# A change to a kernel

A Trainium2 kernel in raw Bass. Each change is traced through the code before it is run; then its result is given, and at the end why.

## The inputs

From the reference program:

~~~python
D_MODEL = 1024
BATCH = 1
SEQ = 512
DEPTH = 2
DEC_BATCH = 8
DEC_SEQ = 1
PAST_LEN = 1024
PAGE_SIZE = 128
N_MIXERS = 2
N_NSA_LAYERS = (DEPTH + 1) // 2
N_SSM_LAYERS = DEPTH // 2
N_HEADS = 16
HEAD_DIM = 64
N_KV_HEADS = 4
GROUP = N_HEADS // N_KV_HEADS
CMP_BLOCK = 32
CMP_STRIDE = 16
CMP_RATIO = CMP_BLOCK // CMP_STRIDE
SEL_BLOCK = 64
TOP_N = 16
WINDOW = 512
Q_CHUNK = 64
ROPE_THETA = 10000.0
Q_W = N_HEADS * HEAD_DIM
KV_W = N_KV_HEADS * HEAD_DIM
IN_W = Q_W + 6 * KV_W + 3 * N_HEADS
SSM_GROUP = 16
SSM_GROUPS = D_MODEL // SSM_GROUP
SSM_STATE = 64
D_FF = 4 * D_MODEL
EPS = 1e-6
NEG = -1e30
FORCE = 1e9
kernel_name = 'nsa_s5_hybrid_decoder_step'
~~~

The reference program's inputs, by name, type and shape:

~~~text
x_prompt: float32 [1, 512, 1024]
x_sample: float32 [8, 1, 1024]
cache_kv_cmp: float32 [1, 80, 128, 2, 4, 64]
cache_kv_sel: float32 [1, 80, 128, 2, 4, 64]
cache_kv_win: float32 [1, 8, 512, 2, 4, 64]
state_ssm: float32 [1, 8, 2, 64, 64]
page_table: int32 [8, 8]
norm_g: float32 [2, 4, 1024]
mlp_w1: float32 [2, 1024, 4096]
mlp_w2: float32 [2, 4096, 1024]
nsa_w_in: float32 [1, 1024, 2608]
nsa_w_o: float32 [1, 1024, 1024]
nsa_cmp_w1: float32 [1, 2, 2048, 64]
nsa_cmp_w2: float32 [1, 2, 64, 64]
nsa_cmp_pe: float32 [1, 2, 32, 64]
s5_a_re: float32 [1, 64, 64]
s5_a_im: float32 [1, 64, 64]
s5_log_dt: float32 [1, 64]
s5_b_re: float32 [1, 64, 64, 16]
s5_b_im: float32 [1, 64, 64, 16]
s5_c_re: float32 [1, 64, 16, 64]
s5_c_im: float32 [1, 64, 16, 64]
s5_d: float32 [1, 1024]
s5_w_glu: float32 [1, 1024, 1024]
s5_b_glu: float32 [1, 1024]
~~~

## The kernel

This version passes the check below. Parts that the changes do not touch are left out, as marked.

~~~python
from contextlib import ExitStack, contextmanager
import numpy as np
import concourse.bass as bass
from concourse import mybir
F32 = mybir.dt.float32
I32 = mybir.dt.int32
ACT = mybir.ActivationFunctionType
ALU = mybir.AluOpType
AX = mybir.AxisListType
P = 128
D = 1024
SEQ = 512
NB = 8
T = SEQ + NB
HALF = T // 2
KD = D // P
QT = SEQ // P
DFF = 4 * D
KF = DFF // P
# ... lines 20 to 71 left out
class Core:
    def __init__(self, nc, ctx, dram):
        self.nc, self.ctx, self.dram, self.sems = nc, ctx, dram, []
        self.psum = ctx.enter_context(nc.psum_tensor("psum", [P, 8, 512], F32))
    def buf(self, name, shape, dt=F32, ctx=None):
# ... lines 77 to 93 left out
CK = 8
NG = 512
MF = D // P
# ... lines 97 to 99 left out
PASSES = 3
KC = CK // 2
def stage_out_mlp(c, layer, w_mix, x, y, places, first, tables):
    nc, ps = c.nc, c.psum
    A_FILLS = 2 * MF
    GROUPS_U = DFF // NG
    PAIRS = 2 * (GROUPS_U - 1)
    MOVED = PAIRS - 3
    NCHUNK = KF // CK
    STEPS = PASSES * NCHUNK
    LAST = MF - 2
# ... lines 111 to 119 left out
    filled, up_done, step_done, last_filled = (c.sem(f"{name}_{s}") for s in ("bank_filled", "up_product_done", "down_product_done", "last_bank_filled"))
# ... lines 121 to 123 left out
    p1_kept, down_joined, y_scaled = c.sem(f"{name}_down_product_kept"), c.sem(f"{name}_down_products_joined"), c.sem(f"{name}_y_scaled")
    squared, added, summed, rooted, recip, scaled, joined, h_squared, h_added = (
        {r: c.sem(f"{name}_{r}_{s}") for r in ("mix", "down")}
# ... lines 127 to 129 left out
    x_ready, h_taken, h_read = c.sem(f"{name}_x_ready"), c.sem(f"{name}_h_taken"), c.sem(f"{name}_h_read")
    h_recip = c.sem(f"{name}_h_recip")
    def cols(h):
        return slice(h * HALF, (h + 1) * HALF)
    def gain(which, k):
        at = (layer * 4 + which) * KD + k
        return c.g_cols[:, at:at + 1]
    hid = c.place(f"{name}_hidden", [P, KF, T], places["hidden"])
    w = [first_w, c.place(f"{name}_w1", [P, CK, NG], places["w1"])]
    temps = places["temps"]
    tmp = c.place(f"{name}_tmp", [P, 4, HALF], temps)
    sq, hsq, acc, hacc, rs, hrs = (c.place(f"{name}_{n}", [P, 2, HALF], temps + (4 + 2 * i) * HALF * 4)
                                   for i, n in enumerate(("sq", "hsq", "acc", "hacc", "rs", "hrs")))
    c.hacc = hacc
    ssm = Ssm(c, tables, joined["down"], h_squared["down"], y_scaled, rooted["down"])
# ... lines 145 to 149 left out
              x[:].rearrange("p k t -> p (k t)").rearrange("p (i k t) -> p i k t", i=4, k=KC)]
    p1_up, u2_up, u3_up, u4_up = sq[:, 0], hsq[:, 0], hsq[:, 1], hacc[:, 0]
    t_up = (hacc[:, 1], sq[:, 1], acc[:, 0], acc[:, 1])
# ... lines 153 to 160 stand in the diff
        return w[(3 + q // 2) % 2], at, NG // 2 + at
    def down_slot(d):
        at = d % 2 * (NG // 2)
# ... lines 164 to 166 left out
    def x_sum(q, i, k):
# ... lines 168 to 170 left out
            return late_t[0][:, i * KC + k]
        if i == 2:
            return late_t[1][:, k]
# ... lines 174 to 180 stand in the diff
            stored = 0
            tables.sp_steps(sp)
            for j in range(1, 2 + GROUPS_U):
                if 2 <= j < 5:
                    sp.wait_ge(filled, 8 * (j - 1))
                elif j >= 5:
# ... lines 187 to 190 left out
                if j == 1:
                    tables.sp_start(sp)
                    sp.dma_start(c.hT[:].rearrange("p k t -> p (k t)"), c.scratch_h).then_inc(c.h_back, 16)
                for n in range(2 * j - 4, 2 * j - 2) if j >= 2 else ():
                    b, half = divmod(n, 2)
                    rows = slice(0, WIN // 2) if half == 0 else slice(WIN // 2, WIN - 1)
# ... lines 197 to 201 left out
            for d in range(STEPS + NCHUNK):
# ... lines 203 to 206 left out
                elif d >= 4:
                    sp.wait_ge(step_done, 7 * (d - 4) + 5)
                    sp.wait_ge(w_sums, 4 * (PAIRS + d - 3))
                r, chunk = divmod(d, NCHUNK)
                wt, at, _ = down_slot(d)
                sp.dma_start(wt[:, :, at:at + 2 * P], down_w[:, chunk * CK:(chunk + 1) * CK, r * 2 * P:(r + 1) * 2 * P]).then_inc(d_landed[d % 4], 16)
                if 4 <= d < 4 + L:
                    tables.sp_spread_k(sp, d - 4)
            sp.wait_ge(step_done, 7 * STEPS)
            ssm.sp_states(sp)
# ... lines 217 to 223 stand in the diff
        def _(pe):
            def start_bank(n):
                if 8 <= n < A_FILLS + 8:
# ... lines 227 to 231 left out
            def product(n, s, k, src, kk, last):
                h, m = n % 8 // 4, n % 4
                if kk == 0:
                    start_bank(n)
                mm = nc.tensor.matmul(ps[:, n % 8, 0:HALF], w[s][:, k, m * P:(m + 1) * P], src[:, kk, cols(h)],
                                      start=(kk == 0), stop=(kk == last))
                if kk == last:
                    mm.then_inc(filled, 1)
            def sum_squares(r, h, n):
                pe.wait_ge(added[r], n)
                nc.tensor.matmul(ps[:, SUM_BANKS[r][h], 0:HALF], c.ones[:], acc[:, h], start=True, stop=True).then_inc(summed[r], 1)
            def sum_h_squares(h):
                pe.wait_ge(h_added["mix"], KD * (h + 1))
                nc.tensor.matmul(ps[:, H_BANKS[h], 0:HALF], c.ones[:], hacc[:, h], start=True, stop=True).then_inc(h_summed, 1)
# ... lines 246 to 265 left out
            for h in range(2):
                for k in range(KD):
                    pe.wait_ge(x_ready, h * KD + k + 1)
# ... lines 269 to 277 left out
            for q in range(PAIRS):
                wt, lo, hi = up_slot(q)
# ... lines 280 to 332 left out
            def first_use(r, e):
# ... lines 334 to 338 left out
                else:
                    pe.wait_ge(down_joined, 7 * (r - 1) + e)
            for st in range(STEPS):
                wt, lo, hi = down_slot(st)
# ... lines 343 to 351 left out
                elif fresh:
                    pe.wait_ge(p1_kept, r)
                part(B1, lambda k: wt[:, k, lo:lo + P], lambda k: hid[:, k0 + k, cols(0)], fresh, ends, step_done)
                if fresh:
                    first_use(r, 1)
                part(B2, lambda k: wt[:, KC + k, lo:lo + P], lambda k: hid[:, k0 + KC + k, cols(0)], fresh, ends, step_done)
# ... lines 358 to 370 left out
                part(B4, lambda k: wt[:, KC + k, hi:hi + P], lambda k: t[:, 3, k], fresh, ends, step_done)
                if fresh:
                    first_use(r, 6)
                part(B5, lambda k: s[:, 0, k], lambda k: t[:, 0, k], fresh, ends, step_done)
                pe.wait_ge(w_sums, ws + 4)
# ... lines 376 to 409 stand in the diff
            def square(r, n, src):
                if n >= 2:
                    act.wait_ge(added[r], n - 1)
                nc.scalar.activation(sq[:, n % 2], src, ACT.Square).then_inc(squared[r], 1)
# ... lines 414 to 416 left out
                square("mix", n, bank)
                nc.scalar.copy(y[:, n // 8 * 4 + n % 4, cols(n % 8 // 4)], bank).then_inc(mix_kept, 1)
            def square_y(n):
# ... lines 420 to 433 stand in the diff
            def relu(i, src):
                if i >= 4:
                    act.wait_ge(hid_done, i - 3)
                nc.scalar.activation(tmp[:, i % 4], src, ACT.Relu).then_inc(relued, 1)
            def hide(i, tile, h):
                act.wait_ge(relued, i + 1)
                nc.scalar.activation(hid[:, tile, cols(h)], tmp[:, i % 4], ACT.Square).then_inc(hid_done, 1)
# ... lines 441 to 445 left out
            root("mix", 0)
            keep_mix(13)
            feed("mix", 0, 0, 3)
            keep_mix(14)
            feed("mix", 0, 3, 5)
            keep_mix(15)
            feed("mix", 0, 5, 6)
            root("mix", 1)
            feed("mix", 0, 6, 8)
            feed("mix", 1, 0, 8)
# ... lines 456 to 461 left out
            for q in range(PAIRS):
# ... lines 463 to 467 left out
                for e in range(4):
# ... lines 469 to 473 left out
                    elif e == 3:
# ... lines 475 to 486 left out
            for r in range(PASSES):
                act.wait_ge(step_done, 7 * (NCHUNK * r + NCHUNK - 1) + 1)
                if r:
                    act.wait_ge(down_joined, 7 * (r - 1) + 2)
# ... lines 491 to 503 stand in the diff
            ve = nc.vector
            def add(r, n, h):
                dve.wait_ge(squared[r], n + 1)
                if n == (0, 4 if r == "mix" else 2)[h]:
                    ve.tensor_copy(acc[:, h], sq[:, n % 2]).then_inc(added[r], 1)
                else:
                    dve.wait_ge(added[r], n)
                    ve.tensor_add(acc[:, h], acc[:, h], sq[:, n % 2]).then_inc(added[r], 1)
            def add_mix(n):
                add("mix", n, n % 8 // 4)
            def add_down(n):
                add("down", n, n % 4 // 2)
            def inverse(r, h):
                dve.wait_ge(rooted[r], h + 1)
                ve.reciprocal(rs[:, h], rs[:, h]).then_inc(recip[r], 1)
                dve.wait_ge(recip[r], h + 1)
            def h_square_read(h):
                dve.wait_ge(h_summed, h + 1)
                ve.tensor_scalar(hrs[:, h], ps[:, H_BANKS[h], 0:HALF], EPS, None, ALU.add).then_inc(h_read, 1)
            def h_square_inverse(h):
                dve.wait_ge(h_read, h + 1)
                ve.reciprocal(hrs[:, h], hrs[:, h]).then_inc(h_recip, 1)
# ... lines 526 to 538 stand in the diff
                            ve.tensor_copy(hacc[:, h], hsq[:, k % 2]).then_inc(h_added[r], 1)
                        else:
                            dve.wait_ge(h_added[r], h * KD + k)
                            ve.tensor_add(hacc[:, h], hacc[:, h], hsq[:, k % 2]).then_inc(h_added[r], 1)
            def weight_sum(i, e):
                s = sums_of(i)
                wt, lo, hi = up_slot(i) if i < PAIRS else down_slot(i - PAIRS)
                a11, a12 = wt[:, 0:KC, lo:lo + P], wt[:, KC:CK, lo:lo + P]
                a21, a22 = wt[:, 0:KC, hi:hi + P], wt[:, KC:CK, hi:hi + P]
# ... lines 548 to 555 left out
                elif i >= PAIRS + 2:
# ... lines 557 to 559 left out
                elif e == 1:
                    ve.tensor_add(s[:, 0], a21, a22).then_inc(w_sums, 1)
                elif e == 2:
# ... lines 563 to 567 left out
            def first_x_sums(t, src, k0, sem):
                ve.tensor_sub(t[:, 0], src[:, k0:k0 + KC, cols(1)], src[:, k0:k0 + KC, cols(0)]).then_inc(sem, 1)
                ve.tensor_sub(t[:, 2], src[:, k0 + KC:k0 + CK, cols(1)], src[:, k0:k0 + KC, cols(1)]).then_inc(sem, 1)
            def next_x_sums(t, src, k0, sem, n):
                dve.wait_ge(sem, n + 1)
                ve.tensor_sub(t[:, 1], src[:, k0 + KC:k0 + CK, cols(1)], t[:, 0]).then_inc(sem, 1)
                dve.wait_ge(sem, n + 3)
                ve.tensor_sub(t[:, 3], src[:, k0 + KC:k0 + CK, cols(0)], t[:, 1]).then_inc(sem, 1)
# ... lines 576 to 607 left out
            dve.wait_ge(x_ready, 2 * KD)
# ... lines 609 to 643 left out
            for s in range(STEPS):
                r, chunk = divmod(s, NCHUNK)
                done = 7 * s
                def joined_product(dst, bank, kept, n, at):
                    dve.wait_ge(step_done, done + at)
                    if n:
                        dve.wait_ge(down_joined, 7 * r + n)
                    ve.tensor_add(dst, ps[:, bank, 0:HALF], kept).then_inc(down_joined, 1)
                def scale_y(n, after):
                    tile, h = y_tile(n)
                    dve.wait_ge(down_joined, after)
                    ve.tensor_mul(y[:, tile, cols(h)], y[:, tile, cols(h)], hrs[:, h]).then_inc(y_scaled, 1)
                ends = chunk == NCHUNK - 1
# ... lines 657 to 672 left out
                if ends:
                    joined_product(y[:, hi, cols(0)], B4, u3_down, 3, 5)
                    joined_product(y[:, hi, cols(1)], B5, u3_down, 4, 6)
                    joined_product(u4_down, B5, u2_down, 5, 6)
                    joined_product(y[:, lo, cols(1)], B3, u4_down, 6, 7)
                    for i, after in enumerate((1, 4, 5, 7)):
# ... lines 679 to 703 stand in the diff
            tables.pool(pool, lambda eng: eng.wait_ge(x_ready, 2 * KD), lambda eng: eng.wait_ge(step_done, 7 * STEPS))
            ssm.pool(pool)
def stage_glu_mlp(c, layer, w_mix, x, y, places, first, bias):
    nc, ps = c.nc, c.psum
    A_FILLS = 2 * MF
    GROUPS_U = DFF // NG
    PAIRS = 2 * (GROUPS_U - 1)
    NCHUNK = KF // CK
    STEPS = PASSES * NCHUNK
    LAST = MF - 2
# ... lines 714 to 719 left out
    filled, up_done, step_done, last_filled = (c.sem(f"{name}_{s}") for s in ("bank_filled", "up_product_done", "down_product_done", "last_bank_filled"))
# ... lines 721 to 724 left out
    p1_kept, down_joined, last_kept = c.sem(f"{name}_down_product_kept"), c.sem(f"{name}_down_products_joined"), c.sem(f"{name}_last_kept")
    squared, added, summed, rooted, recip, scaled, joined = (
        {r: c.sem(f"{name}_{r}_{s}") for r in ("mix", "down")}
        for s in ("squared", "added", "summed", "rooted", "recip", "scaled", "joined"))
    x_ready = c.sem(f"{name}_x_ready")
    h_squared, h_added, h_summed, h_rooted, h_recip = (
        c.sem(f"{name}_{s}") for s in ("h_squared", "h_added", "h_summed", "h_rooted", "h_recip"))
    y_turned, act_kept, rows_done, y_gained, y_written = (c.sem(f"{name}_y_{s}") for s in ("turned", "kept_act", "rows_done", "gained", "written"))
    def cols(h):
        return slice(h * HALF, (h + 1) * HALF)
    def tokens(buf, which):
        return buf[:].rearrange("p h t -> p (h t)")[:, which]
    def width(part):
        return PARTS[part].stop - PARTS[part].start
    def gain(which, k):
        at = (layer * 4 + which) * KD + k
        return c.g_cols[:, at:at + 1]
    hid = c.place(f"{name}_hidden", [P, KF, T], places["hidden"])
# ... lines 743 to 745 left out
    sq, hsq, acc, hacc, rs, hrs = (c.place(f"{name}_{n}", [P, 2, HALF], temps + (4 + 2 * i) * HALF * 4)
                                   for i, n in enumerate(("sq", "hsq", "acc", "hacc", "rs", "hrs")))
    sums = c.place(f"{name}_w_sums", [P, 2, 4, KC, P], places["sums"])
# ... lines 749 to 755 left out
    PARTS = [slice(HALF, T), slice(P, HALF), slice(0, P)]
    LAST_BANKS = [(0, 1), (2, 6), (4, 5)]
    SUM_BANKS = {"mix": (0, 4), "down": (7, 7, 7)}
    ROW_BANKS = {"h0": (3, 5), 3: (0, 1), 4: (3, 2), 2: (0, 1), 1: (3, 6), 0: (2, 4)}
    def up_slot(q):
        at = q % 2 * P
        return w[(3 + q // 2) % 2], at, NG // 2 + at
    def down_slot(d):
        at = d % 2 * (NG // 2)
# ... lines 765 to 768 left out
    with nc.Block() as block:
        @block.sync
        def _(sp):
# ... lines 772 to 779 left out
            for d in range(STEPS + NCHUNK):
# ... lines 781 to 788 left out
                wt, at, _ = down_slot(d)
                sp.dma_start(wt[:, :, at:at + 2 * P], down_w[:, chunk * CK:(chunk + 1) * CK, r * 2 * P:(r + 1) * 2 * P]).then_inc(d_landed[d % 4], 16)
# ... lines 791 to 794 left out
            for kk in range(2):
                sp.wait_ge(rows_done, kk + 1)
# ... lines 797 to 800 left out
        def _(pe):
# ... lines 802 to 814 left out
            def sum_squares(r, h, n):
                pe.wait_ge(added[r], n)
                nc.tensor.matmul(ps[:, SUM_BANKS[r][h], 0:HALF], c.ones[:], acc[:, h], start=True, stop=True).then_inc(summed[r], 1)
            def sum_h_squares(h, bank):
                pe.wait_ge(h_added, KD * (h + 1))
                nc.tensor.matmul(ps[:, bank, 0:HALF], c.ones[:], hacc[:, h], start=True, stop=True).then_inc(h_summed, 1)
# ... lines 821 to 839 left out
            for h in range(2):
                for k in range(KD):
                    pe.wait_ge(x_ready, h * KD + k + 1)
# ... lines 843 to 851 left out
            for q in range(PAIRS):
                wt, lo, hi = up_slot(q)
# ... lines 854 to 892 left out
            for st in range(STEPS):
                wt, lo, hi = down_slot(st)
# ... lines 895 to 929 left out
            def last_products(part, m, chunk):
                wt, lo, hi = down_slot(STEPS + chunk)
                at = (lo, hi)[m]
                for k in range(CK):
                    kk = chunk * CK + k
                    mm = nc.tensor.matmul(ps[:, LAST_BANKS[part][m], 0:width(part)], wt[:, k, at:at + P], hid[:, kk, PARTS[part]],
                                          start=(kk == 0), stop=(kk == KF - 1))
                if chunk == NCHUNK - 1:
                    mm.then_inc(last_filled, 1)
            def sum_part(part, n):
                pe.wait_ge(added["down"], n)
                nc.tensor.matmul(ps[:, SUM_BANKS["down"][part], 0:width(part)], c.ones[:], tokens(acc, PARTS[part]),
                                 start=True, stop=True).then_inc(summed["down"], 1)
# ... lines 943 to 950 left out
            pe.wait_ge(p1_kept, PASSES)
            for chunk in range(NCHUNK):
# ... lines 953 to 955 left out
                if chunk == 0:
                    pe.wait_ge(down_joined, 7 * (PASSES - 1) + 1)
                last_products(0, 1, chunk)
            pe.wait_ge(down_joined, 7 * PASSES)
# ... lines 960 to 966 left out
            for chunk in range(NCHUNK):
                last_products(2, 0, chunk)
                if chunk == 0:
                    pe.wait_ge(rooted["down"], 1)
                    sum_part(1, 2 * LAST + 4)
                if chunk == 1:
                    pe.wait_ge(joined["down"], KD)
# ... lines 974 to 978 left out
            for chunk in range(NCHUNK):
                last_products(2, 1, chunk)
                if chunk == 1:
                    pe.wait_ge(joined["down"], 2 * KD)
                    pe.wait_ge(act_kept, 4)
                    turn_rows(c.hT, ROW_BANKS[2], 2)
                if chunk == 2:
# ... lines 986 to 988 left out
                    pe.wait_ge(y_gained, LAST)
# ... lines 990 to 1001 left out
            nc.tensor.matmul(total, sq[:, 1, 0:P], c.ones[:, 0:NB], start=False, stop=True).then_inc(summed["down"], 1)
# ... lines 1003 to 1005 left out
        def _(act):
# ... lines 1007 to 1018 left out
            def square_last(part, m):
                n = 2 * (LAST + part) + m
                act.wait_ge(last_filled, 2 * part + m + 1)
                act.wait_ge(added["down"], n - 1)
                nc.scalar.activation(sq[:, n % 2, 0:width(part)], ps[:, LAST_BANKS[part][m], 0:width(part)], ACT.Square).then_inc(squared["down"], 1)
            def keep_last(part, m):
                square_last(part, m)
                nc.scalar.copy(y[:, LAST + m, PARTS[part]], ps[:, LAST_BANKS[part][m], 0:width(part)]).then_inc(last_kept, 1)
# ... lines 1027 to 1029 left out
            def root_down(part):
                act.wait_ge(summed["down"], part + 1)
                nc.scalar.activation(tokens(rs, PARTS[part]), ps[:, SUM_BANKS["down"][part], 0:width(part)], ACT.Sqrt,
                                     bias=c.eps[:]).then_inc(rooted["down"], 1)
# ... lines 1034 to 1040 left out
            def root(r, h):
                act.wait_ge(summed[r], h + 1)
                nc.scalar.activation(rs[:, h], ps[:, SUM_BANKS[r][h], 0:HALF], ACT.Sqrt, bias=c.eps[:]).then_inc(rooted[r], 1)
# ... lines 1044 to 1046 left out
            def feed(h, k0, k1):
                for k in range(k0, k1):
                    act.wait_ge(joined["mix"], h * KD + k + 1)
                    nc.scalar.mul(x[:, k, cols(h)], c.hT[:, k, cols(h)], gain(2, k)).then_inc(x_ready, 1)
                    if h * KD + k >= 2:
                        act.wait_ge(h_added, h * KD + k - 1)
                    nc.scalar.activation(hsq[:, k % 2], c.hT[:, k, cols(h)], ACT.Square).then_inc(h_squared, 1)
# ... lines 1054 to 1111 left out
        def _(dve):
# ... lines 1113 to 1125 left out
            def add_down(n):
                add("down", n, n % 4 // 2)
            def inverse(r, h):
                dve.wait_ge(rooted[r], h + 1)
                ve.reciprocal(rs[:, h], rs[:, h]).then_inc(recip[r], 1)
                dve.wait_ge(recip[r], h + 1)
# ... lines 1132 to 1135 left out
            def join(r, h, s0, s1):
                for s in range(s0, s1):
                    if s < KD:
                        ve.scalar_tensor_tensor(y[:, s, cols(h)], y[:, s, cols(h)], gain(1, s), rs[:, h],
                                                ALU.mult, ALU.mult).then_inc(scaled[r], 1)
                    if 1 <= s <= KD:
                        k = s - 1
                        dve.wait_ge(scaled[r], h * KD + k + 1)
                        ve.tensor_add(c.hT[:, k, cols(h)], c.hT[:, k, cols(h)], y[:, k, cols(h)]).then_inc(joined[r], 1)
                    if s >= 3:
                        k = s - 3
                        dve.wait_ge(h_squared, h * KD + k + 1)
                        if k == 0:
                            ve.tensor_copy(hacc[:, h], hsq[:, k % 2]).then_inc(h_added, 1)
                        else:
                            dve.wait_ge(h_added, h * KD + k)
                            ve.tensor_add(hacc[:, h], hacc[:, h], hsq[:, k % 2]).then_inc(h_added, 1)
            def add_last(part, m):
                n = 2 * (LAST + part) + m
                dve.wait_ge(squared["down"], n + 1)
                dve.wait_ge(added["down"], n)
                ve.tensor_add(tokens(acc, PARTS[part]), tokens(acc, PARTS[part]), sq[:, n % 2, 0:width(part)]).then_inc(added["down"], 1)
            def join_last(part):
                where, factor = PARTS[part], tokens(rs, PARTS[part])
# ... lines 1160 to 1169 left out
                        dve.wait_ge(scaled["down"], part * KD + tile)
                        ve.tensor_add(c.hT[:, tile - 1, where], c.hT[:, tile - 1, where], y[:, tile - 1, where]).then_inc(joined["down"], 1)
# ... lines 1172 to 1188 left out
            def weight_sums(i, half):
                s = sums[:, i % 2]
                wt, lo, hi = up_slot(i) if i < PAIRS else down_slot(i - PAIRS)
# ... lines 1192 to 1315 left out
def stage_project(c):
    nc, ps = c.nc, c.psum
# ... lines 1318 to 1323 left out
    squared, rooted, inverse, diag_made, spread, rs_kept = (c.sem(f"x_{n}") for n in ("squared", "rooted", "inverse", "diag_made", "spread", "rs_kept"))
# ... lines 1325 to 1345 left out
    with ExitStack() as mine:
# ... lines 1347 to 1354 left out
        rs = old[:, 0:T]
# ... lines 1356 to 1375 left out
        with nc.Block() as block:
# ... lines 1377 to 1429 left out
            def _(pe):
# ... lines 1431 to 1442 left out
                for i in range(2 * (QT + 1)):
                    t, kk = i // 2, i % 2
# ... lines 1445 to 1543 left out
            def _(act):
                act.wait_ge(preset, 2)
                for i in range(2 * (QT + 1)):
                    t, kk = i // 2, i % 2
# ... lines 1548 to 1579 left out
            def _(dve):
# ... lines 1581 to 1592 left out
                for i in range(2 * (QT + 1)):
                    t, kk = i // 2, i % 2
# ... lines 1595 to 1718 left out
def stage_compress(c, cache):
    nc, ps = c.nc, c.psum
# ... lines 1721 to 1724 left out
    turned, kept, summed = c.sem("cmp_turned"), [c.sem("cmp_kept_dve"), c.sem("cmp_kept_act")], c.sem("cmp_summed")
    shifted, added, gelued = c.sem("cmp_shifted"), c.sem("cmp_added"), c.sem("cmp_gelued")
# ... lines 1727 to 1729 left out
    with ExitStack() as mine:
        xt = c.buf("cmp_xt", [P, 2, STRIDE, 2 * P], ctx=mine)
        PE0 = 2 * NSUBP
        bias = c.buf("cmp_bias", [P, 2, 2], ctx=mine)
# ... lines 1734 to 1938 left out
def stage_prompt_attention(c, cache):
    nc, ps = c.nc, c.psum
    NU = NH // 2 * 2 * QT
    LAG, LAG_PV = 4, 6
    PR = 5
# ... lines 1944 to 1948 left out
    scored, lowered, exped, recip = (c.sem(f"att_{x}") for x in ("scored", "lowered", "exped", "recip"))
    scaled, turned = ([c.sem(f"att_{x}_{par}") for par in ("even", "odd")] for x in ("scaled", "turned"))
    kept = [c.sem(f"att_kept_{half}") for half in ("first", "second")]
    o_filled, o_kept = c.sem("att_o_filled"), c.sem("att_o_kept")
    with ExitStack() as mine:
# ... lines 1954 to 1979 left out
        with nc.Block() as block:
# ... lines 1981 to 2148 left out
            def _(act):
# ... lines 2150 to 2164 left out
                for n in range(NU + LAG_PV + 1):
                    if LAG <= n < NU + LAG:
                        keep_second(n - LAG)
                    if n < NU:
                        hp, kind, i = unit(n)
                        w = (i + 1) * P
                        for par in range(2):
                            act.wait_ge(lowered, 2 * n + par + 1)
                            nc.scalar.activation(pr[:, n % PR, par, 0:w], pr[:, n % PR, par, 0:w], ACT.Exp, scale=-1.0,
                                                 bias=low[:, n % PR, par:par + 1], accum_out=tot[:, n % PR, par:par + 1]).then_inc(exped, 1)
# ... lines 2175 to 2234 left out
    nc, ps = c.nc, c.psum
# ... lines 2236 to 2243 left out
        for which, src in enumerate((c.qT, c.qrT)):
# ... lines 2245 to 2254 left out
        for which in range(2):
# ... lines 2256 to 2265 left out
class SampleCache:
    PARTS = (2, 0, 1)
# ... lines 2268 to 2272 left out
        self.k_landed = [[[c.sem(f"sa_k_landed_{j}_{part}_{e}") for e in ("sp", "pool")] for part in range(3)] for j in range(2)]
# ... lines 2274 to 2284 left out
        at = 16 * {(0, 1): 0, (1, 2): 1, (1, 0): 2, (1, 1): 3}[j, part] + 4 * q
        return self.more[:, at:at + 4]
    def v_slots(self, b, n):
        region, at = divmod(b * NC_S + 4 * n, 16)
# ... lines 2289 to 2296 left out
        at = b * NPAGE + j
# ... lines 2298 to 2335 left out
def stage_sample_attention(c, cache):
    nc, ps = c.nc, c.psum
    PARTS = cache.PARTS
# ... lines 2339 to 2637 left out
class SsmTables:
    def __init__(self, c):
        nc = c.nc
        self.c, at = c, c.place
# ... lines 2642 to 2667 left out
        self.gain = at("sd_gain", [P, D], 124416)
# ... lines 2669 to 2685 left out
    def sp_start(self, sp):
# ... lines 2687 to 2696 left out
        sp.dma_start(self.gain[:], norm.to_broadcast([P, D])).then_inc(self.b_loaded, 16)
# ... lines 2698 to 2727 left out
        at = (L - 1 - t) * CH
# ... lines 2729 to 2737 left out
        c, nc, ps = self.c, self.c.nc, self.c.psum
# ... lines 2739 to 2745 left out
        c, nc, ps = self.c, self.c.nc, self.c.psum
# ... lines 2747 to 2776 left out
        nc, ps = self.c.nc, self.c.psum
# ... lines 2778 to 2788 left out
        nc, ps = self.c.nc, self.c.psum
# ... lines 2790 to 2796 left out
        nc, ps = self.c.nc, self.c.psum
# ... lines 2798 to 2809 left out
        c, ve = self.c, self.c.nc.vector
# ... lines 2811 to 2892 left out
        c, ve = self.c, self.c.nc.gpsimd
# ... lines 2894 to 2975 left out
class Ssm:
    def __init__(self, c, tables, joined, h_squared, y_scaled, rooted):
        at = c.place
        self.c, self.tables, self.joined, self.h_squared, self.y_scaled, self.rooted = c, tables, joined, h_squared, y_scaled, rooted
        self.state_in, self.state_turned, self.state_kept, self.cleared, self.strip_ready = (c.sem(f"ss_{x}") for x in ("state_in", "state_turned", "state_kept", "cleared", "strip_ready"))
        self.h_added, self.h_summed, self.h_rooted, self.h_masked, self.x_turned = (c.sem(f"ss_{x}") for x in ("h_added", "h_summed", "h_rooted", "h_masked", "x_turned"))
# ... lines 2982 to 2985 left out
        self.h_late, self.h_ready, self.fin_kept = c.sem("ss_h_late"), c.sem("ss_h_ready"), c.sem("ss_last_kept")
        self.hxs = c.vt_all[:].rearrange("p k i q x -> p k (i q x)")[:, :, 0:2 * QK * (YCOLS + 1)].rearrange("p k (i q x) -> p k i q x", i=2, q=QK)
        self.ut = at("ut", [P, G, XCOLS], 0)
        self.tz = at("tz", [P, G, LC], 53248)
# ... lines 2990 to 2996 stand in the diff
        self.rs = at("ss_rs", [P, NCH + 2 * NB], 148480)
        self.h0 = at("ss_h0", [P, 2, GP, NB], 148992)
# ... lines 2999 to 3023 left out
    def pe(self, pe):
        c, nc, ps, ut, z, tz = self.c, self.c.nc, self.c.psum, self.ut, self.z, self.tz
        U = 0
        Z = (2, 4, 2, 6, 4, 2, 6, 6)
        S = (6, 4, 2, 6, 4, 2, 6, 6)
        Y = (0, 0, 0, 2, 0, 2, 0, 2)
# ... lines 3030 to 3042 stand in the diff
                    pe.wait_ge(self.z_kept, 2 * n - 1 + b)
                for t in range(4):
                    nc.tensor.transpose(ps[0:NCH, U + b, t * P:(t + 1) * P], tokens[:, b * 4 + t], c.ident[:])
                edge = slice(0, P) if b == 0 else slice(3 * P, 4 * P)
                nc.tensor.matmul(ps[NCH:YCOLS, U + b, edge], c.hT[:, k, SEQ:T], c.ident[:], start=True, stop=True,
                                 tile_position=(0, NCH)).then_inc(self.x_turned, 1)
        def turn_z(k):
# ... lines 3050 to 3052 left out
            elif k == 2:
                pe.wait_ge(self.ut_kept, 1)
            elif k == 7:
# ... lines 3056 to 3060 left out
        def sum_squares():
            pe.wait_ge(self.strip_ready, 1)
            pe.wait_ge(self.h_ready, 1)
            tokens = c.hacc[:].rearrange("p h t -> p (h t)")
            for t in range(L):
                nc.tensor.matmul(ps[:, 6, 0:NCH], self.strip[:, (L - 1 - t) * CH:(L - 1 - t) * CH + P],
                                 tokens[:, 0:SEQ].rearrange("p (n t) -> p t n", t=L)[:, t], start=(t == 0), stop=(t == L - 1))
            for i, t in enumerate((L - 1, 0)):
                mm = nc.tensor.matmul(ps[:, 6, NCH + i * NB:NCH + (i + 1) * NB], self.strip[:, (L - 1 - t) * CH:(L - 1 - t) * CH + P],
                                      tokens[:, SEQ:T], start=True, stop=True)
            mm.then_inc(self.h_summed, 1)
# ... lines 3072 to 3174 left out
        for k in range(4, KD):
# ... lines 3176 to 3181 left out
            elif k == 6:
# ... lines 3183 to 3185 left out
    def act(self, act):
        c, nc, ps = self.c, self.c.nc, self.c.psum
        def keep_z(k, b):
            act.wait_ge(self.x_turned, 2 * self.turns.index(k) + b + 1)
            if k >= 4 and b == 0:
                act.wait_ge(self.z_turned, (6, 8, 2, 4)[k - 4])
# ... lines 3192 to 3201 stand in the diff
            for w in range(2 if k < KD - 1 else 1):
                act.wait_ge(self.y_done, 2 * k + w + 1)
                nc.scalar.copy(self.yz[0:YCOLS, k % 2, :, :, w].rearrange("p t q c -> p q t c"),
                               ps[0:YCOLS, (0, 0, 0, 2, 0, 2, 0, 2)[k] + w, :].rearrange("p (q t c) -> p q t c", q=QK, c=CH)).then_inc(self.y_kept, 1)
        def gelu(k):
            y = c.xT[:, k, 0:SEQ].rearrange("p (n t) -> p t n", t=L)
            for b in range(2):
                act.wait_ge(self.y_turned, 2 * k + b + 1)
                out = ps[:, 4 + b, 0:4 * YCOLS].rearrange("p (t x) -> p t x", t=4)
                if b == 0:
                    nc.scalar.activation(c.xT[:, k, SEQ:T], out[:, 0, 0:NB], ACT.Gelu_apprx_tanh)
# ... lines 3213 to 3221 left out
        nc.scalar.mul(rows[:, :, 0], c.rho[:], 0.0)
# ... lines 3223 to 3242 left out
        nc.scalar.activation(self.rs[:], ps[:, 6, 0:NCH + 2 * NB], ACT.Sqrt, bias=c.eps[:]).then_inc(self.h_rooted, 1)
# ... lines 3244 to 3258 left out
    def dve_clear(self, dve):
        dve.wait_ge(self.y_scaled, 2 * (MF - 2) + 2)
        self.c.nc.vector.memset(self.c.psum[NCH:YCOLS, 0:2, :], 0.0).then_inc(self.cleared, 1)
    def dve(self, dve):
        c, nc, ps, rot, rs = self.c, self.c.nc, self.c.psum, self.c.rot, self.rs
        t2, xs = self.t2, self.xs
        Z = (2, 4, 2, 6, 4, 2, 6, 6)
        S = (6, 4, 2, 6, 4, 2, 6, 6)
        def four(x):
            return x.rearrange("p (q s) -> p q s", q=QK)
        def keep_ut(k):
# ... lines 3270 to 3274 left out
            nc.vector.tensor_mul(u[:, :, 0:NB].rearrange("p (b g) x -> p b g x", b=2), src[:, :, :, NCH:],
                                 rs[:, YCOLS:].unsqueeze(1).unsqueeze(1).to_broadcast([P, 2, 4, NB])).then_inc(self.ut_kept, 1)
# ... lines 3277 to 3290 left out
        def scan(k):
# ... lines 3292 to 3301 left out
            dve.wait_ge(self.x_mixed, 6 * k + 6)
            for i in range(2):
                ins = nc.vector.tensor_tensor_scan(self.gs[:, k % 2, i, :], self.rt[:, k], packed[:, i], 0.0, ALU.mult, ALU.add)
# ... lines 3305 to 3317 stand in the diff
        nc.vector.reciprocal(rs[:], rs[:]).then_inc(self.h_masked, 1)
        dve.wait_ge(self.h_masked, 3)
        for i in range(2):
            at = slice(NCH + i * NB, NCH + (i + 1) * NB)
            nc.vector.tensor_scalar(rs[:, at], rs[:, at], self.mask[:, i:i + 1], None, ALU.mult).then_inc(self.h_masked, 1)
# ... lines 3323 to 3335 left out
    def pool(self, pool):
        c, nc, rot, gs, b2, h0, xs = self.c, self.c.nc, self.c.rot, self.gs, self.b2, self.h0, self.xs
        ve = nc.gpsimd
        link = Chain(c, pool, "ss_pool_link")
        def four(x):
# ... lines 3341 to 3349 stand in the diff
        pool.wait_ge(self.state_kept, 1)
        ta, tb = (gs[:, 0, i].rearrange("p (q b) -> p q b", b=NB) for i in range(2))
        def wide(i):
# ... lines 3353 to 3359 left out
        for k in range(KD):
            qs, g, h = slice(k * QK, (k + 1) * QK), gs[:, k % 2], self.hx(k)
# ... lines 3362 to 3385 left out
        c.cols = c.buf("cols", [P, KD])
        c.g_cols = c.buf("g_cols", [P, 8 * KD])
        c.ones = c.buf("ones", [P, P])
        c.eps = c.buf("eps", [P, 1])
        c.hT = c.buf("hT", [P, KD, T])
# ... lines 3391 to 3435 left out
~~~

## The check

Each version is built for the chip and then run in the instruction-level simulator with its race detector on. The run must end, and the outputs must be finite and agree with the reference within bounds. A version can fail by a data race, a semaphore race, a deadlock, NaN or inf, wrong values, a read of memory that it has not written, or a refusal by the build. The simulator fills memory that was never written with NaN and refuses most reads of bytes that still belong to an earlier tile.

## Change 1, to the kernel above

~~~diff
--- before.py
+++ after.py
@@ -153,8 +153,9 @@
     p1_down, u2_down, u3_down, u4_down = hsq[:, 0], hsq[:, 1], hacc[:, 0], hacc[:, 1]
     U1, U2, U7, U6, U4, U5, U3 = 0, 1, 2, 3, 0, 1, 2
     B1, B2, B7, B6, B4, B5, B3 = 0, 1, 2, 6, 4, 5, 3
-    LAST_BANKS = {(0, 0): 0, (0, 1): 1, (1, 0): 2, (1, 1): 6}
-    SUM_BANKS = {"mix": (0, 4), "down": (7, 4)}
+    RUNS = [slice(HALF, T), slice(P, HALF), slice(0, P)]
+    LAST_BANKS = [(0, 1), (3, 5), (2, 6)]
+    SUM_BANKS = {"mix": (0, 4), "down": (7, 7, 4)}
     H_BANKS = (5, 0)
     def up_slot(q):
         at = q % 2 * P
@@ -174,7 +175,11 @@
         return late_t[2][:, k] if k < KC - 1 else late_t[3][:, 0]
     def y_tile(n):
         r, i = divmod(n, 4)
-        return 2 * r + ((0, 1, 1, 0) if r < PASSES else (0, 1, 0, 1))[i], i // 2
+        return 2 * r + (0, 1, 1, 0)[i], i // 2
+    def of_run(buf, run):
+        return buf[:].rearrange("p h t -> p (h t)")[:, RUNS[run]]
+    def width(run):
+        return RUNS[run].stop - RUNS[run].start
     with nc.Block() as block:
         @block.sync
         def _(sp):
@@ -217,7 +222,7 @@
             for i, (k0, k1) in enumerate(((0, 3), (3, 7), (7, 8))):
                 sp.wait_ge(h_taken, 1 + i)
                 tables.sp_vt_in(sp, k0, k1)
-            sp.wait_ge(last_filled, 4)
+            sp.wait_ge(last_filled, 6)
             ssm.sp(sp)
             sp.wait_ge(win_moved, 16 * 2 * NB)
         @block.tensor
@@ -376,34 +381,41 @@
                 if fresh:
                     first_use(r, 7)
                 part(B3, lambda k: s[:, 3, k], lambda k: hid[:, k0 + KC + k, cols(1)], fresh, ends, step_done)
-            def last_product(h, m, chunk, k):
+            def last_products(run, m, chunk):
                 wt, lo, hi = down_slot(STEPS + chunk)
                 at = (lo, hi)[m]
-                kk = chunk * CK + k
-                mm = nc.tensor.matmul(ps[:, LAST_BANKS[h, m], 0:HALF], wt[:, k, at:at + P], hid[:, kk, cols(h)],
-                                      start=(kk == 0), stop=(kk == KF - 1))
-                if kk == KF - 1:
+                for k in range(CK):
+                    kk = chunk * CK + k
+                    mm = nc.tensor.matmul(ps[:, LAST_BANKS[run][m], 0:width(run)], wt[:, k, at:at + P], hid[:, kk, RUNS[run]],
+                                          start=(kk == 0), stop=(kk == KF - 1))
+                if chunk == NCHUNK - 1:
                     mm.then_inc(last_filled, 1)
-                return mm
+                elif run == 2 and m == 1:
+                    mm.then_inc(h_taken, 1)
+            def sum_run(run):
+                pe.wait_ge(added["down"], 2 * (LAST + run) + 2)
+                nc.tensor.matmul(ps[:, SUM_BANKS["down"][run], 0:width(run)], c.ones[:], of_run(acc, run), start=True, stop=True).then_inc(summed["down"], 1)
             pe.wait_ge(p1_kept, PASSES)
             for chunk in range(NCHUNK):
                 d = STEPS + chunk
                 pe.wait_ge(d_landed[d % 4], 16 * (d // 4 + 1))
-                for m in range(2):
-                    if chunk == 0 and m == 1:
-                        pe.wait_ge(down_joined, 7 * (PASSES - 1) + 1)
-                    for k in range(CK):
-                        last_product(0, m, chunk, k)
+                last_products(0, 0, chunk)
+                if chunk == 0:
+                    pe.wait_ge(down_joined, 7 * (PASSES - 1) + 1)
+                last_products(0, 1, chunk)
             pe.wait_ge(down_joined, 7 * PASSES)
             for m in range(2):
                 for chunk in range(NCHUNK):
-                    for k in range(CK):
-                        mm = last_product(1, m, chunk, k)
-                    if m == 1 and chunk < NCHUNK - 1:
-                        mm.then_inc(h_taken, 1)
+                    last_products(1, m, chunk)
                     if m == 0 and chunk == 0:
-                        sum_squares("down", 0, 2 * MF - 2)
-            sum_squares("down", 1, 2 * MF)
+                        sum_run(0)
+            for chunk in range(NCHUNK):
+                for m in range(2):
+                    last_products(2, m, chunk)
+                if chunk == 0:
+                    pe.wait_ge(rooted["down"], 1)
+                    sum_run(1)
+            sum_run(2)
             ssm.pe(pe)
         @block.scalar
         def _(act):
@@ -420,14 +432,27 @@
                 tile, h = y_tile(n)
                 act.wait_ge(y_scaled, n + 1)
                 square("down", n, y[:, tile, cols(h)])
+            def square_last(run, m):
+                n = 2 * (LAST + run) + m
+                act.wait_ge(y_scaled, n + 1)
+                act.wait_ge(added["down"], n - 1)
+                nc.scalar.activation(sq[:, n % 2, 0:width(run)], y[:, LAST + m, RUNS[run]], ACT.Square).then_inc(squared["down"], 1)
+            def root_run(run):
+                act.wait_ge(summed["down"], run + 1)
+                nc.scalar.activation(of_run(rs, run), ps[:, SUM_BANKS["down"][run], 0:width(run)], ACT.Sqrt, bias=c.eps[:]).then_inc(rooted["down"], 1)
+            def square_run(run):
+                for k in range(KD):
+                    act.wait_ge(joined["down"], run * KD + k + 1)
+                    if run * KD + k >= 2:
+                        act.wait_ge(h_added["down"], run * KD + k - 1)
+                    nc.scalar.activation(hsq[:, k % 2, 0:width(run)], c.hT[:, k, RUNS[run]], ACT.Square).then_inc(h_squared["down"], 1)
             def root(r, h):
                 act.wait_ge(summed[r], h + 1)
                 nc.scalar.activation(rs[:, h], ps[:, SUM_BANKS[r][h], 0:HALF], ACT.Sqrt, bias=c.eps[:]).then_inc(rooted[r], 1)
             def feed(r, h, k0, k1):
                 for k in range(k0, k1):
                     act.wait_ge(joined[r], h * KD + k + 1)
-                    if r == "mix":
-                        nc.scalar.mul(x[:, k, cols(h)], c.hT[:, k, cols(h)], gain(2, k)).then_inc(x_ready, 1)
+                    nc.scalar.mul(x[:, k, cols(h)], c.hT[:, k, cols(h)], gain(2, k)).then_inc(x_ready, 1)
                     if h * KD + k >= 2:
                         act.wait_ge(h_added[r], h * KD + k - 1)
                     nc.scalar.activation(hsq[:, k % 2], c.hT[:, k, cols(h)], ACT.Square).then_inc(h_squared[r], 1)
@@ -491,13 +516,12 @@
                 nc.scalar.copy(p1_down, ps[:, B1, 0:HALF]).then_inc(p1_kept, 1)
                 for i in range(4):
                     square_y(4 * r + i)
-            square_y(2 * LAST)
-            square_y(2 * LAST + 1)
-            root("down", 0)
-            feed("down", 0, 0, 8)
-            square_y(2 * LAST + 2)
-            square_y(2 * LAST + 3)
-            root("down", 1)
+            for run in range(3):
+                for m in range(2):
+                    square_last(run, m)
+                root_run(run)
+                if run < 2:
+                    square_run(run)
             ssm.act(act)
         @block.vector
         def _(dve):
@@ -526,13 +550,13 @@
             def join(r, h, s0, s1):
                 for s in range(s0, s1):
                     if s < KD:
-                        ve.scalar_tensor_tensor(y[:, s, cols(h)], y[:, s, cols(h)], gain(1 if r == "mix" else 3, s), rs[:, h],
+                        ve.scalar_tensor_tensor(y[:, s, cols(h)], y[:, s, cols(h)], gain(1, s), rs[:, h],
                                                 ALU.mult, ALU.mult).then_inc(scaled[r], 1)
                     if 1 <= s <= KD:
                         k = s - 1
                         dve.wait_ge(scaled[r], h * KD + k + 1)
                         ve.tensor_add(c.hT[:, k, cols(h)], c.hT[:, k, cols(h)], y[:, k, cols(h)]).then_inc(joined[r], 1)
-                    if s >= 3 and (r, h) != ("down", 1):
+                    if s >= 3:
                         k = s - 3
                         dve.wait_ge(h_squared[r], h * KD + k + 1)
                         if k == 0:
@@ -679,25 +703,42 @@
                         scale_y(4 * r + i, 7 * r + after)
                     for i in range(4):
                         add_down(4 * r + i)
-            def keep_last(h, m):
-                dve.wait_ge(last_filled, 2 * h + m + 1)
-                ve.tensor_mul(y[:, LAST + m, cols(h)], ps[:, LAST_BANKS[h, m], 0:HALF], hrs[:, h]).then_inc(y_scaled, 1)
+            def keep_last(run, m):
+                dve.wait_ge(last_filled, 2 * run + m + 1)
+                ve.tensor_mul(y[:, LAST + m, RUNS[run]], ps[:, LAST_BANKS[run][m], 0:width(run)], of_run(hrs, run)).then_inc(y_scaled, 1)
+            def add_last(run, m):
+                n = 2 * (LAST + run) + m
+                dve.wait_ge(squared["down"], n + 1)
+                dve.wait_ge(added["down"], n)
+                ve.tensor_add(of_run(acc, run), of_run(acc, run), sq[:, n % 2, 0:width(run)]).then_inc(added["down"], 1)
+            def join_run(run):
+                factor, sums, where = of_run(rs, run), of_run(hacc, run), RUNS[run]
+                dve.wait_ge(rooted["down"], run + 1)
+                ve.reciprocal(factor, factor).then_inc(recip["down"], 1)
+                dve.wait_ge(recip["down"], run + 1)
+                dve.wait_ge(y_scaled, 2 * (LAST + run) + 2)
+                for s in range(KD + (3 if run < 2 else 1)):
+                    if s < KD:
+                        ve.scalar_tensor_tensor(y[:, s, where], y[:, s, where], gain(3, s), factor, ALU.mult, ALU.mult).then_inc(scaled["down"], 1)
+                    if 1 <= s <= KD:
+                        dve.wait_ge(scaled["down"], run * KD + s)
+                        ve.tensor_add(c.hT[:, s - 1, where], c.hT[:, s - 1, where], y[:, s - 1, where]).then_inc(joined["down"], 1)
+                    if s >= 3 and run < 2:
+                        k = s - 3
+                        dve.wait_ge(h_squared["down"], run * KD + k + 1)
+                        if k:
+                            dve.wait_ge(h_added["down"], run * KD + k)
+                            ve.tensor_add(sums, sums, hsq[:, k % 2, 0:width(run)]).then_inc(h_added["down"], 1)
+                        else:
+                            ve.tensor_copy(sums, hsq[:, k % 2, 0:width(run)]).then_inc(h_added["down"], 1)
             dve.wait_ge(down_joined, 7 * PASSES)
-            keep_last(0, 0)
-            keep_last(0, 1)
-            for n in (2 * LAST, 2 * LAST + 1):
-                add_down(n)
-            inverse("down", 0)
-            dve.wait_ge(y_scaled, 2 * LAST + 2)
-            join("down", 0, 0, KD + 3)
-            keep_last(1, 0)
-            add_down(2 * LAST + 2)
-            ssm.dve_clear(dve)
-            keep_last(1, 1)
-            add_down(2 * LAST + 3)
-            inverse("down", 1)
-            dve.wait_ge(y_scaled, 2 * LAST + 4)
-            join("down", 1, 0, KD + 1)
+            for run in range(3):
+                for m in range(2):
+                    keep_last(run, m)
+                    add_last(run, m)
+                if run == 1:
+                    ssm.dve_clear(dve)
+                join_run(run)
             ssm.dve(dve)
         @block.gpsimd
         def _(pool):
@@ -2990,7 +3031,7 @@
         z, early_y = at("ss_z", [P, 2, 8, L, CH], 118784), at("ss_z_more", [P, 2, 8, L, CH], 153984)
         self.z = [z[:, 0], z[:, 1], early_y[:, 0], early_y[:, 1], early_y[:, 0], early_y[:, 1], z[:, 0], z[:, 1]]
         self.turns = (0, 1, 2, 3, 6, 7, 4, 5)
-        self.squares = at("ss_squares", [P, 6, HALF], 103744)
+        self.squares = at("ss_squares", [P, 6, P], 103744)
         self.srow = at("ss_state_rows", [GP, 2 * NB, P], 143360)
         self.gs = at("ss_g", [P, 2, 2, QK * NCH], 143360)
         self.b2 = at("ss_b2", [P, QK * NCH], 147456)
@@ -3030,13 +3071,13 @@
         TURN = 4
         def turn_states():
             pe.wait_ge(self.state_in, 16)
-            pe.wait_ge(self.rooted, 1)
+            pe.wait_ge(self.rooted, 2)
             for r in range(2 * NB):
                 mm = nc.tensor.transpose(ps[:, 7, r * GP:(r + 1) * GP], self.srow[:, r, :], c.ident[0:GP, 0:GP])
             mm.then_inc(self.state_turned, 1)
         def turn_u(k):
             n = self.turns.index(k)
-            pe.wait_ge(self.joined, KD + k + 1)
+            pe.wait_ge(self.joined, 2 * KD + k + 1)
             tokens = c.hT[:, k, 0:SEQ].rearrange("p (n t) -> p t n", t=L)
             for b in range(2):
                 if n >= 1:
@@ -3192,10 +3233,10 @@
             nc.scalar.copy(self.z[k][0:YCOLS, :, b * 4:b * 4 + 4].rearrange("p g t c -> p t g c"),
                            ps[0:YCOLS, b, :].rearrange("p (t g c) -> p t g c", t=4, c=CH)).then_inc(self.z_kept, 1)
         def square(k):
-            act.wait_ge(self.joined, KD + k + 1)
+            act.wait_ge(self.joined, 2 * KD + k + 1)
             if k >= 6:
                 act.wait_ge(self.h_added, 1)
-            nc.scalar.activation(self.squares[:, k % 6], c.hT[:, k, HALF:], ACT.Square).then_inc(self.h_squared, 1)
+            nc.scalar.activation(self.squares[:, k % 6], c.hT[:, k, 0:P], ACT.Square).then_inc(self.h_squared, 1)
         def keep_y(k):
             if k >= 2:
                 act.wait_ge(self.y_turned, 2 * k - 2)
@@ -3305,13 +3346,13 @@
             ins.then_inc(self.scanned, 1)
         late = self.squares[:, 5]
         for n, k in enumerate((6, 7)):
-            dve.wait_ge(self.h_squared, KD + k + 1)
+            dve.wait_ge(self.h_squared, 2 * KD + k + 1)
             if n:
                 dve.wait_ge(self.h_late, n)
             nc.vector.tensor_add(late, late, self.squares[:, k % 6]).then_inc(self.h_late, 1)
         dve.wait_ge(self.h_added, 4)
         dve.wait_ge(self.h_late, 2)
-        nc.vector.tensor_add(c.hacc[:, 1], c.hacc[:, 1], late).then_inc(self.h_ready, 1)
+        nc.vector.tensor_add(c.hacc[:, 0, 0:P], c.hacc[:, 0, 0:P], late).then_inc(self.h_ready, 1)
         for i, at in enumerate((P - CH, 0)):
             nc.vector.tensor_reduce(self.mask[:, i:i + 1], c.ident[:, at:at + CH], AX.X, ALU.add).then_inc(self.h_masked, 1)
         dve.wait_ge(self.h_rooted, 1)
@@ -3341,9 +3382,9 @@
             return x.rearrange("p (q s) -> p q s", q=QK)
         link(ve.memset(self.strip[:], 0.0))
         ve.memset(self.strip[:, (L - 1) * CH:L * CH], 1.0 / D).then_inc(self.strip_ready, 1)
-        hacc = c.hacc[:, 1]
+        hacc = c.hacc[:, 0, 0:P]
         for k in range(1, 5):
-            pool.wait_ge(self.h_squared, KD + k + 1)
+            pool.wait_ge(self.h_squared, 2 * KD + k + 1)
             if k >= 2:
                 pool.wait_ge(self.h_added, k - 1)
             ve.tensor_add(hacc, self.squares[:, 0] if k == 1 else hacc, self.squares[:, k]).then_inc(self.h_added, 1)
~~~

### Trace

1. Hunks in order.
   - `RUNS` = columns 260:520, 128:260, 0:128; `LAST_BANKS` = (0,1),(3,5),(2,6); "down" `SUM_BANKS` = 7,7,4.
   - `y_tile` loses its last case; `of_run` and `width` are new.
   - SP waits `last_filled` 6.
   - PE: `last_products` and `sum_run` replace the two-half products.
   - ACT: `square_last`, `root_run`, `square_run`; `feed` becomes mix-only.
   - DVE: `join` becomes mix-only; `keep_last` now takes a run; `add_last`, `join_run` are new; `dve_clear` moves.
   - Ssm: `squares` shrinks to [P,6,128]; `rooted` 1 becomes 2; `joined` and `h_squared` offsets go from KD to 2*KD; the late sum moves from `hacc[:,1]` to `hacc[:,0,0:P]`.

2. Shapes. T = 520, HALF = 260, so the widths are 260, 132, 128, which sum to 520. Flat column j of a [P,2,HALF] buffer is token j, so `of_run` on `acc`, `hacc`, `rs`, `hrs` matches `RUNS` on `y`, `hT`, `hid`. Matmul outputs are at most 260 fp32 in one bank. `squares` falls from 6240 to 3072 bytes per partition, so space shrinks.

3. PSUM at entry to the products. Do banks 3 and 5 still hold unread down products? B3 = 3 and B5 = 5; `pe.wait_ge(down_joined, 7 * PASSES)` stands before run 1, and the last `joined_product` calls on B5 and B3 are among those 21 increments. Run 0 uses banks 0 and 1, guarded by `p1_kept` 3 and `down_joined` 15. Banks 2, 6 and 4 come after the 21 too. The matmul groups that are open together lie in different banks, so the bank-wide clear by a first matmul, which the Trainium skill's PSUM page describes, touches no other group.

4. `last_filled`. Run 0: chunk 3 gives 1 (m=0) and 2 (m=1). Run 1: chunk 3 of m=0 gives 3, of m=1 gives 4. Run 2: chunk 3 gives 5, then 6. `keep_last` waits for 2*run+m+1 = 1..6, the same order. SP's 6 now covers the last read of `hid` and the weights.

5. `h_taken`. It rises for run 2, m=1, chunks 0, 1, 2: three times, matching waits 1, 2, 3. Could `sp_vt_in` land on tiles that run 2 still needs? The loop is chunk outside and m inside, so at value 1 both m products on tiles 0..7 are issued and, by the Trainium skill's TensorE page, matmuls complete in program order. The amount freed per value is one chunk of eight tiles, and runs 0 and 1 are already through.

6. Squares and sums. The passes give `squared` and `added` 12 each, n = 0..11. Run 0 has n = 12, 13; run 1 has 14, 15; run 2 has 16, 17. `square_last` at n=12 needs `y_scaled` 13 (12 from `scale_y` plus the first `keep_last`) and `added` 11, so slot 0's earlier reader n=10 is done. n=13 needs `added` 12. At n=17, `added` 16 frees slot 1. `add_last` waits `squared` n+1 and `added` n. `sum_run` waits 14, 16, 18. While PE reads `acc` 260:520, DVE may write `acc` 128:260, which is disjoint.

7. Bank 7 reuse. `sum_run(1)` overwrites what `root_run(0)` reads; `pe.wait_ge(rooted["down"], 1)` stands before it. `turn_states` writes bank 7 after `rooted` 2, which is `root_run(1)`. Does it collide with `root_run(2)`? That reads bank 4. Bank 4's next use follows `turn_u`, whose `joined` 17 lies behind the DVE reciprocal that waited for `rooted` 3.

8. Deadlock over run 0 and run 1.
   - DVE does keep/add for run 0 (`added` 14). PE has run 1, m=0, chunk 0, then `sum_run(0)`, giving `summed` 1. ACT roots, then enters `square_run(0)`.
   - DVE `join_run(0)` at s=3 waits `h_squared` 1; ACT gave it after `joined` 1, made at s=1. At s=10 it waits `h_squared` 8, needing `joined` 8 from s=8 and `h_added` 6.
   - DVE then takes run 1; PE filled 3 and 4 without waiting on that join. `sum_run(1)` waits `added` 16, which needs ACT's two `square_last` calls after `square_run(0)`.
   - `sum_run(2)` needs `added` 18, after `join_run(1)`, which needs `summed` 2, already issued earlier on PE. No cycle.

9. `hsq` across runs. Run 1, k=0 waits `h_added` 7, so run 0's k=6, the previous user of slot 0, is consumed. k=1 waits 8. Its older use as `p1_down` and `u2_down` is behind `joined`, which DVE raises only after `down_joined` 21.

10. `y` in place. `join_run(1)` scales `y[:, 6, 128:260]`; its `square_last` reader finished, through `rooted` 2, `summed` 2, `added` 16. It also waits `y_scaled` 16. In run 2 the wait is 18, and 12 + 6 = 18. `scaled` waits are run*8+s, for example 9 at run 1, s=1, which the s=0 instruction supplies. `recip` is waited at run+1 before `factor` is read.

11. `dve_clear`. Moved behind run 1's adds, it waits `y_scaled` 14, met by run 0's reads of banks 0 and 1. PE is then past run 1, on banks 2, 6 or sum bank 7, so nothing else touches banks 0 and 1 until `turn_u`, behind `joined` 17, which DVE raises after the clear.

12. Ssm counts. `h_squared["down"]` is 16 after two `square_run`s; `square(k)` adds 17+k, matching 2*KD+k+1. `joined` is 16 before `join_run(2)`, and `turn_u` at 17 means every column of tile k is joined, runs 0 and 1 being earlier on the DVE.

13. `hacc`. Who writes each column before `sum_squares` reads all 520? Run 0 writes 260:520, run 1 writes 128:260, Pool writes 0:128 from `squares` 0..4, and DVE adds 5, 6, 7 through `late`. `squares[:,0]` is overwritten by k=6 only after `h_added` 1, as is slot 1 by k=7. Pool starts at `h_squared` 18, past DVE's last use of `hacc[:,0]` as `u3_down`. PE waits `h_ready`, raised by a later DVE instruction than the run sums; the VectorE queue is strict FIFO, and `h_ready` also lies behind `h_squared` 24, hence `joined` 24. The run sums end long before.

14. Operands. `tensor_mul` takes one PSUM input; no GpSimd operand is in PSUM. `y_tile` is left only for n < 12, where the old r < PASSES branch is kept. The table and Ssm lines left out could hold another count of `joined` or `rooted`, which cannot be read here.

15. Forecast: a pass. The riskiest new access is the second write of bank 7 by `sum_run(1)`, closed by `pe.wait_ge(rooted["down"], 1)`; next is the move of the late sum to `hacc[:, 0, 0:P]`, whose writers are disjoint in columns. No printed line yields a fault.

Verdict before the run: it passes the check (chance of passing: 86 in 100).

### Result

The version passed the check.

## Why change 1 passed

A near version failed with a data race:

~~~text
RaceCondition: Single-core race (core 0)
WRITE(tz_8697) without proper synchronization with prior op READ(l0_hidden_8687) which is PE instruction #4070, but this WRITE is only synchronized with PE instructions through #4060. The current op is SDMA packets on HWDGE queue of SP (qSPDynamicHW) engines 0,1,2,3,4,5,6,7,8,9,10,11,12,13,14,15 (#366 on engine 0).
Prior Instruction I-10593 :  PE Matmult out=[dt.float32@psum_set+3072:[[4096, 128], [1, 128]]] in=[dt.float32@l0_hidden_8687_set+13000:[[16640, 128], [1, 128]], dt.float32@l0_w1_8688_set+896:[[4096, 128], [1, 128]]] start_tensor_calc=False stop_tensor_calc=False tile_size=(128, 128) tile_position=(0, 0) 
[cut]
~~~

From that version to this one:

~~~diff
--- before.py
+++ after.py
@@ -223,5 +223,5 @@
                 sp.wait_ge(h_taken, 1 + i)
                 tables.sp_vt_in(sp, k0, k1)
-            sp.wait_ge(last_filled, 4)
+            sp.wait_ge(last_filled, 6)
             ssm.sp(sp)
             sp.wait_ge(win_moved, 16 * 2 * NB)
~~~

The place that the near version shows to break is SP's wait before `ssm.sp(sp)`. Change 1 turns four last products into six, so `last_filled` reaches 4 at the end of run 1. Run 2, which still reads `hid`, ends at 6. `sp.wait_ge(last_filled, 6)` therefore stands behind the last matmul that reads `hid`. In the old kernel 4 was the final value, so 4 protected the same overwrite there.

The near version differs by that line alone, with 4. The message names a DMA write of `tz` from SP's queue against a PE read of `l0_hidden`. PSUM offset 3072 = 6 × 512 is bank 6, `LAST_BANKS[2][1]`. Hidden offset 13000 = 25 × 520 is tile 25 with columns 0:128: run 2, m=1, chunk 3, k=1. The best earlier cover is `h_taken` 3, raised at the end of chunk 2's m=1, likely PE #4060. Eight m=0 matmuls and two of m=1 then lead to #4070, as printed.

The deciding rule comes from the code and the message: the wait must reach the count that the last reader raises. Matmuls complete in program order (the Trainium skill's TensorE page), so 6 covers every earlier read.

On a chip. No chip run of this version is shown, and a pass in the simulator leaves that open.

The trace in hindsight. The forecast was right. Step 4 decided it: "SP's 6 now covers the last read of `hid` and the weights", though it did not name `tz` as the buffer that follows. Step 15 is false in "whose writers are disjoint in columns": Pool and DVE both write `hacc[:, 0, 0:P]`, and `dve.wait_ge(self.h_added, 4)` orders them, as step 13's own account of `late` implies. Step 6 is false, without harm, in "DVE may write `acc` 128:260" while PE reads 260:520: DVE reaches run 1's `add_last` only after `join_run(0)`, whose `rooted` 1 follows the end of `sum_run(0)`. Step 15 also ranked bank 7 as riskiest; the near run shows a failure at SP's wait, while bank 7 without its wait is not run. Steps 5, 7 and 14 rest partly on left-out lines: where `sp_vt_in` writes, later uses of bank 4, and other semaphore counts. The pass settles those for the simulator.

To carry over. When a change splits products into more pieces that raise one semaphore, recount every wait on it, on DMA queues too, and check that the wait before a buffer is overwritten reaches the count raised by the last reader.
